# A change to a kernel

A Trainium2 kernel in Tile. Each change is traced through the code before it is run; then its result is given, and at the end why.

## The reference

~~~python
import jax, jax.numpy as jnp
from jax import lax
import numpy as np
D_MODEL = 1024
BATCH = 1
SEQ = 1024
DEPTH = 1
MIX_WIDTH = D_MODEL
CONV_WIDTH = MIX_WIDTH // 2
CONV_GROUPS = 8
CONV_K = 3
RET_WIDTH = MIX_WIDTH - CONV_WIDTH
RET_HEADS = 4
RET_HEAD_DIM = RET_WIDTH // RET_HEADS
RET_CHUNK = 128
ROPE_BASE = 10000.0
D_FF = 4 * D_MODEL
NORM_EPS = 1e-6
IN_COLS = 3 * CONV_WIDTH + 4 * RET_WIDTH
kernel_name = "hymba_conv_retention_hybrid"
def rms_norm(x, g, eps=NORM_EPS):
    xf = x.astype(jnp.float32)
    y = xf * lax.rsqrt(jnp.mean(xf * xf, axis=-1, keepdims=True) + eps)
    return (y * g.astype(jnp.float32)).astype(x.dtype)
def group_rms_norm(x, g, n_groups, eps=NORM_EPS):
    shp = x.shape
    xg = x.reshape(shp[:-1] + (n_groups, shp[-1] // n_groups)).astype(jnp.float32)
    y = xg * lax.rsqrt(jnp.mean(xg * xg, axis=-1, keepdims=True) + eps)
    return (y.reshape(shp) * g.astype(jnp.float32)).astype(x.dtype)
def rotary(x, positions):
    half = x.shape[-1] // 2
    inv_freq = 1.0 / (ROPE_BASE ** (jnp.arange(half, dtype=jnp.float32) / half))
    ang = positions.astype(jnp.float32)[:, None] * inv_freq[None, :]
    cos = jnp.cos(ang)[None, :, None, :].astype(x.dtype)
    sin = jnp.sin(ang)[None, :, None, :].astype(x.dtype)
    x1, x2 = x[..., :half], x[..., half:]
    return jnp.concatenate([x1 * cos - x2 * sin, x2 * cos + x1 * sin], axis=-1)
def causal_dwconv3(u, w):
    up = jnp.pad(u, ((0, 0), (CONV_K - 1, 0), (0, 0)))
    s = u.shape[1]
    return up[:, 0:s] * w[0] + up[:, 1:s + 1] * w[1] + up[:, 2:s + 2] * w[2]
def chunkwise_retention(q, k, v):
    b, s, h, d = q.shape
    nc = s // RET_CHUNK
    dt = q.dtype
    to_chunks = lambda t: t.reshape(b, nc, RET_CHUNK, h, d).transpose(0, 3, 1, 2, 4)
    qc, kc, vc = to_chunks(q), to_chunks(k), to_chunks(v)
    log_gamma = jnp.log(1.0 - 2.0 ** (-5.0 - jnp.arange(h, dtype=jnp.float32)))
    idx = jnp.arange(RET_CHUNK, dtype=jnp.float32)
    diff = idx[:, None] - idx[None, :]
    intra_decay = jnp.where(diff[None] >= 0,
                            jnp.exp(log_gamma[:, None, None] * jnp.maximum(diff, 0.0)[None]),
                            0.0).astype(dt)
    zeta = jnp.exp(log_gamma[:, None] * (RET_CHUNK - 1 - idx)[None]).astype(dt)
    xi = jnp.exp(log_gamma[:, None] * (idx + 1.0)[None]).astype(dt)
    chunk_decay = jnp.exp(log_gamma * RET_CHUNK).astype(dt)
    scores = jnp.einsum('bhncd,bhnmd->bhncm', qc, kc) * intra_decay[None, :, None]
    o_intra = jnp.einsum('bhncm,bhnme->bhnce', scores, vc)
    kv = jnp.einsum('bhnmd,bhnme->nbhde', kc * zeta[None, :, None, :, None], vc)
    def step(state, kv_n):
        new_state = chunk_decay[None, :, None, None] * state + kv_n
        return new_state, state
    _, s_prev = lax.scan(step, jnp.zeros_like(kv[0]), kv)
    o_cross = jnp.einsum('bhncd,nbhde->bhnce', qc * xi[None, :, None, :, None], s_prev)
    o = o_intra + o_cross
    return o.transpose(0, 2, 3, 1, 4).reshape(b, s, h, d)
def hybrid_mixer(u, w_in, conv_w, conv_norm_g, ret_norm_g, w_out):
    b, s, _ = u.shape
    z = u @ w_in
    c0 = 3 * CONV_WIDTH
    cb, cc, ch = jnp.split(z[..., :c0], 3, axis=-1)
    rq, rk, rv, rg = jnp.split(z[..., c0:], 4, axis=-1)
    y_conv = cb * causal_dwconv3(cc * ch, conv_w)
    y_conv = group_rms_norm(y_conv, conv_norm_g, CONV_GROUPS)
    positions = jnp.arange(s)
    q = rotary(rq.reshape(b, s, RET_HEADS, RET_HEAD_DIM), positions)
    k = rotary(rk.reshape(b, s, RET_HEADS, RET_HEAD_DIM), positions) * (RET_HEAD_DIM ** -0.5)
    v = rv.reshape(b, s, RET_HEADS, RET_HEAD_DIM)
    o = chunkwise_retention(q, k, v).reshape(b, s, RET_WIDTH)
    y_ret = group_rms_norm(o, ret_norm_g, RET_HEADS) * jax.nn.silu(rg)
    return jnp.concatenate([y_conv, y_ret], axis=-1) @ w_out
def sq_relu_mlp(u, w_up, w_down):
    hdn = jax.nn.relu(u @ w_up)
    return (hdn * hdn) @ w_down
def setup_inputs(seed: int = 0) -> dict:
    key = jax.random.key(seed)
    ks = jax.random.split(key, 11)
    f32 = jnp.float32
    x = jax.random.normal(ks[0], (BATCH, SEQ, D_MODEL), f32)
    norm1_g = 1.0 + 0.05 * jax.random.normal(ks[1], (D_MODEL,), f32)
    w_in = jax.random.normal(ks[2], (D_MODEL, IN_COLS), f32) * D_MODEL ** -0.5
    conv_w = jax.random.normal(ks[3], (CONV_K, CONV_WIDTH), f32) * CONV_K ** -0.5
    conv_norm_g = 1.0 + 0.05 * jax.random.normal(ks[4], (CONV_WIDTH,), f32)
    ret_norm_g = 1.0 + 0.05 * jax.random.normal(ks[5], (RET_WIDTH,), f32)
    w_out = jax.random.normal(ks[6], (MIX_WIDTH, D_MODEL), f32) * MIX_WIDTH ** -0.5
    norm2_g = 1.0 + 0.05 * jax.random.normal(ks[7], (D_MODEL,), f32)
    w_up = jax.random.normal(ks[8], (D_MODEL, D_FF), f32) * D_MODEL ** -0.5
    w_down = jax.random.normal(ks[9], (D_FF, D_MODEL), f32) * D_FF ** -0.5
    final_norm_g = 1.0 + 0.05 * jax.random.normal(ks[10], (D_MODEL,), f32)
    return {"x": x, "norm1_g": norm1_g, "w_in": w_in, "conv_w": conv_w,
            "conv_norm_g": conv_norm_g, "ret_norm_g": ret_norm_g, "w_out": w_out,
            "norm2_g": norm2_g, "w_up": w_up, "w_down": w_down,
            "final_norm_g": final_norm_g}
def reference(x, norm1_g, w_in, conv_w, conv_norm_g, ret_norm_g, w_out,
              norm2_g, w_up, w_down, final_norm_g):
    h = x
    for _ in range(DEPTH):
        h = h + hybrid_mixer(rms_norm(h, norm1_g), w_in, conv_w, conv_norm_g, ret_norm_g, w_out)
        h = h + sq_relu_mlp(rms_norm(h, norm2_g), w_up, w_down)
    return rms_norm(h, final_norm_g)
_drawn_inputs = setup_inputs
def setup_inputs(seed=0):
    import zlib
    import numpy as np
    out = dict(_drawn_inputs(seed))
    spreads = {}
    factors = {'ret_norm_g': 3.195, 'conv_norm_g': 2.812}
    for name, (base, spread) in spreads.items():
        noise = np.random.default_rng([zlib.crc32(name.encode()), seed]).standard_normal(out[name].shape)
        drawn = base * np.exp(spread * noise) if base else spread * noise
        out[name] = __import__('jax').numpy.asarray(drawn.astype(out[name].dtype))
    for name, factor in factors.items():
        out[name] = (out[name] * factor).astype(out[name].dtype)
    return out
~~~

## The kernel

This version passes the check below. Lines that stand in the diff are not repeated here, as marked.

~~~python
from contextlib import ExitStack
import numpy as np
import concourse.bass as bass
import concourse.tile as tile
from concourse import mybir
from concourse.masks import make_identity
from concourse._compat import with_exitstack
F32 = mybir.dt.float32
F32R = mybir.dt.float32r
AF = mybir.ActivationFunctionType
ALU = mybir.AluOpType
PSUM = bass.MemoryType.PSUM
P = 128
D = 1024
T = 1024
H = 512
KT = D // P
# ... lines 18 to 25 stand in the diff
@with_exitstack
def hybrid_layer(
    ctx: ExitStack,
    tc: tile.TileContext,
    xT: bass.AP,
    w_in: bass.AP,
    w_v: bass.AP,
    w_out: bass.AP,
    w_up: bass.AP,
    w_down: bass.AP,
    small: bass.AP,
    rope: bass.AP,
    decay: bass.AP,
    zeta: bass.AP,
    outT: bass.AP,
):
    nc = tc.nc
    act, dve, pool = nc.scalar, nc.vector, nc.gpsimd
# ... lines 44 to 51 stand in the diff
    xp = mixer.enter_context(tc.tile_pool(name="xp", bufs=1))
    ctx.enter_context(tc.manual_schedule())
    n_ = [0]
    def nm(s):
        n_[0] += 1
        return f"{s}{n_[0]}"
    def unit(dt=F32, s="u"):
# ... lines 59 to 66 stand in the diff
        return ap.bitcast(F32)
    hs = [slice(0, H), slice(H, T)]
    sm = cp.tile([P, NSMALL], F32, name="sm")
    nc.sync.dma_start(sm, small)
    xt = [unit(s="xt") for _ in range(KT)]
    wv = [unit(s="wv") for _ in range(KT // 2)]
    for k in range(KT):
        nc.sync.dma_start(xt[k][:, hs[0]], xT[k * P : (k + 1) * P, hs[0]])
# ... lines 75 to 114 stand in the diff
    blkr = xp.tile([P, P], F32R, name="blkr")
    dve.tensor_copy(blkr, blk)
    ident = xp.tile([P, P], F32, name="ident")
    make_identity(nc, ident)
    def split_scaled(src, g, sl, hi, lo):
        act.activation(hi[:, sl], src[:, sl], AF.Copy, scale=g)
        dve.scalar_tensor_tensor(
            lo[:, sl], src[:, sl], g, f32(hi[:, sl]), ALU.mult, ALU.subtract
        )
    def add_square(ssq, src, sl, first):
        if first:
            act.square(ssq[:, sl], src[:, sl])
        else:
            t = tmp()
            n = sl.stop - sl.start
            act.square(t[:, :n], src[:, sl])
            pool.tensor_add(ssq[:, sl], ssq[:, sl], t[:, :n])
    uh = [unit(F32R, "uh") for _ in range(KT)]
# ... lines 133 to 140 stand in the diff
            if half == 0:
                vs = hs[k % 2]
# ... lines 143 to 149 stand in the diff
    nc.sync.dma_start(zxt, zeta)
    ropes = [unit(s="rope") for _ in range(6)]
    for i, t in enumerate(ropes):
        nc.sync.dma_start(t, rope[i])
    def rnorm_tokens(ssq_, sl, R, pool_=pr):
        n = sl.stop - sl.start
        b = bank(pool_)
        nc.tensor.matmul(b[:, :n], ones, ssq_[:, sl], start=True, stop=True)
        t = tmp()
        act.activation(t[:, :n], b[:, :n], AF.Sqrt, bias=eps, scale=1.0 / D)
        dve.reciprocal(R[:, sl], t[:, :n])
    v = [unit(s="v") for _ in range(NC_ // 2)]
    rtok = cp.tile([P, NC_], F32, name="rtok")
    zr = xp.tile([P, NH, NC_], F32, name="zr")
    for half in range(2):
        vb = [bank(pr if half else pm) for _ in range(4)]
        for k in range(KT):
            vs = hs[k % 2]
            for a, b in ((uh, vh), (uh, vl), (ul, vh)):
                for i in range(4):
                    tsl = slice((half * 4 + i) * P, (half * 4 + i + 1) * P)
                    nc.tensor.matmul(
                        vb[i],
                        a[k][:, tsl],
                        b[k // 2][:, vs],
                        start=(k == 0 and a is uh and b is vh),
                        stop=(k == KT - 1 and a is ul),
                    )
            if half == 1 and k == 3:
                for sl in hs:
                    rnorm_tokens(ssq, sl, R, pm)
                for i in (0, 1, 4, 5, 2, 3):
                    pool.tensor_mul(ropes[i], ropes[i], R)
                for c, sl in ((0, hs[0]), (4, hs[1])):
                    t = tmp().rearrange("p (a b) -> p a b", b=P)
                    dve.tensor_mul(
                        t,
                        R[:, sl].rearrange("p (a b) -> p a b", b=P),
                        ident[:, None, :].to_broadcast([P, 4, P]),
                    )
                    dve.reduce_sum(rtok[:, c : c + 4], t, axis=mybir.AxisListType.X)
                for h in range(NH):
                    dve.tensor_scalar_mul(zr[:, h, :], rtok, zxt[:, h : h + 1])
# ... lines 193 to 215 stand in the diff
    asked, begun, ending, y_ends = [], [], [], []
    def begin():
        while asked and 2 * len(begun) + len(ending) < 4:
            y, w, inv_n, done = asked.pop(0)
            sq = tmp()
            sh, slo = (xp.tile([P, H], F32R, tag="s", name=nm("s"), bufs=4) for _ in range(2))
            act.square(sq, y)
            act.copy(sh, sq)
            dve.tensor_sub(slo, sq, f32(sh))
            begun.append((w, sh, slo, inv_n, done))
    def sums():
        for w, sh, slo, inv_n, done in begun:
            b = bank(pr)
            nc.tensor.matmul(b, w, sh, start=True, stop=False)
            nc.tensor.matmul(b, w, slo, start=False, stop=True)
            rt = xp.tile([P, H], F32, tag="s", name=nm("r"), bufs=4)
            act.activation(rt, b, AF.Sqrt, bias=eps, scale=inv_n)
            ending.append((rt, done))
        begun.clear()
    def end():
        for rt, done in ending:
            dve.reciprocal(rt, rt)
        for rt, done in ending:
            done(rt)
        end_y()
        ending.clear()
    def put_y(idx, sl, yn):
        act.copy(y_h[idx][:, sl], yn)
        y_ends.append((y_l[idx][:, sl], yn, y_h[idx][:, sl]))
    def end_y():
        for lo, yn, hi in y_ends:
            dve.tensor_sub(lo, yn, f32(hi))
        y_ends.clear()
    def new_y(idx):
        if y_h[idx] is None:
            y_h[idx], y_l[idx] = unit(F32R, "yh"), unit(F32R, "yl")
    steps = []
    def step():
        while steps:
            try:
                next(steps[0])
                break
# ... lines 258 to 265 stand in the diff
        end()
    def rot_tiles(ct, st):
        ac, as_ = unit(s="ac"), unit(s="as")
        def evac_a(A):
            for half, sl in enumerate(hs):
                dve.tensor_mul(ac[:, sl], A[half], ct[:, sl])
                dve.tensor_mul(as_[:, sl], A[half], st[:, sl])
        tile_in(evac_a, True)
        q = [unit(s="q") for _ in range(2)]
        def evac(B):
            for half, sl in enumerate(hs):
                t2, t3 = tmp(), tmp()
                dve.tensor_mul(t2, B[half], st[:, sl])
                dve.tensor_mul(t3, B[half], ct[:, sl])
                lo_, up_ = slice(0, 64), slice(64, 128)
                pool.tensor_sub(q[0][lo_, sl], ac[lo_, sl], t2[lo_])
                dve.tensor_sub(q[1][lo_, sl], ac[up_, sl], t2[up_])
                dve.tensor_add(q[0][up_, sl], t3[lo_], as_[lo_, sl])
                pool.tensor_add(q[1][up_, sl], t3[up_], as_[up_, sl])
        tile_in(evac, True)
        return q
    o_n = {}
    def gate_tile(h):
        g = unit(s="g")
        def evac(z):
            new_y(4 + h)
            t = [tmp(), tmp()]
            for half, sl in enumerate(hs):
                dve.tensor_mul(t[half], z[half], R[:, sl])
                act.activation(g[:, sl], t[half], AF.Silu)
            for half, sl in enumerate(hs):
                dve.scalar_tensor_tensor(
                    t[half], g[:, sl], sm[:, RG + h : RG + h + 1], o_n[h][:, sl],
                    ALU.mult, ALU.mult,
                )
                put_y(4 + h, sl, t[half])
            end_y()
        tile_in(evac)
    def retention(p, q, k):
        h0 = 2 * p
        S = None
        pend = None
        o = [unit(s="o") for _ in range(2)]
        for c in range(NC_ + 1):
            new = None
            if c < NC_:
                sl = slice(c * P, (c + 1) * P)
                bs = bank(pr)
                for j in range(2):
                    nc.tensor.matmul(
                        bs[:, j * P : (j + 1) * P], k[j][:, sl], q[j][:, sl], start=True, stop=True
                    )
                kz = None
                if c < NC_ - 1:
                    bt = bank(pr)
                    for j in range(2):
                        nc.tensor.transpose(bt[:, j * P : (j + 1) * P], k[j][:, sl], ident)
                sc = xp.tile([P, 2 * P], F32, tag="h", name=nm("h"), bufs=4)
                dve.scalar_tensor_tensor(
                    sc, bs[:, : 2 * P], rtok[:, c : c + 1],
                    dec[:, h0 : h0 + 2, :].rearrange("p a b -> p (a b)"), ALU.mult, ALU.mult,
                )
                if c < NC_ - 1:
                    kz = xp.tile([P, 2 * P], F32, tag="h", name=nm("h"), bufs=4)
                    for j in range(2):
                        act.activation(
                            kz[:, j * P : (j + 1) * P],
                            bt[:, j * P : (j + 1) * P],
                            AF.Copy,
                            scale=zr[:, h0 + j, c : c + 1],
                        )
                new = (c, sc, kz)
            if pend is not None:
                pc, sc, kz = pend
                psl = slice(pc * P, (pc + 1) * P)
                vt = v[pc // 2]
                v0 = (pc % 2) * H + h0 * P
                bo = bank(pr)
                for j in range(2):
                    js = slice(j * P, (j + 1) * P)
                    vj = vt[:, v0 + j * P : v0 + (j + 1) * P]
                    nc.tensor.matmul(bo[:, js], vj, sc[:, js], start=True, stop=(S is None))
                    if S is not None:
                        nc.tensor.matmul(bo[:, js], S[:, js], q[j][:, psl], start=False, stop=True)
                if kz is not None:
                    bk = bank(pr)
                    for j in range(2):
                        js = slice(j * P, (j + 1) * P)
                        vj = vt[:, v0 + j * P : v0 + (j + 1) * P]
                        nc.tensor.matmul(bk[:, js], kz[:, js], vj, start=True, stop=True)
                for j in range(2):
                    act.copy(o[j][:, psl], bo[:, j * P : (j + 1) * P])
                if kz is not None:
                    Sn = xp.tile([P, 2 * P], F32, tag="S", name=nm("S"), bufs=2)
                    if S is None:
                        dve.tensor_copy(Sn, bk[:, : 2 * P])
                    else:
                        for j in range(2):
                            js = slice(j * P, (j + 1) * P)
                            dve.scalar_tensor_tensor(
                                Sn[:, js], S[:, js], gammas[h0 + j] ** P, bk[:, js], ALU.mult, ALU.add
                            )
                    S = Sn
                if pc % 4 == 3:
                    half = pc // 4
                    for j in range(2):
                        def done(rt, j=j, half=half):
                            pool.tensor_mul(o[j][:, hs[half]], o[j][:, hs[half]], rt)
                            o_n[h0 + j] = o[j]
                        asked.append((o[j][:, hs[half]], onesr, 1.0 / P, done))
            pend = new
            yield
    def conv_tiles(i):
        a, cv = unit(s="a"), unit(s="cv")
        w = [sm[:, CW + 3 * i + j : CW + 3 * i + j + 1] for j in range(3)]
        def evac_c(z):
            for half, sl in enumerate(hs):
                dve.tensor_mul(a[:, sl], z[half], R[:, sl])
        def evac_h(z):
            for half, sl in enumerate(hs):
                t = tmp()
                dve.tensor_mul(t, z[half], R[:, sl])
                pool.tensor_mul(a[:, sl], a[:, sl], t)
            for sl in hs:
                act.activation(cv[:, sl], a[:, sl], AF.Copy, scale=w[2])
                for j in (1, 2):
                    to = slice(max(sl.start, j), sl.stop)
                    dve.scalar_tensor_tensor(
                        cv[:, to], a[:, to.start - j : to.stop - j], w[2 - j], cv[:, to],
                        ALU.mult, ALU.add,
                    )
        def evac_b(z):
            new_y(i)
            for half, sl in enumerate(hs):
                t = tmp()
                dve.tensor_mul(t, z[half], R[:, sl])
                pool.tensor_mul(a[:, sl], t, cv[:, sl])
                def done(rt, sl=sl):
                    yn = tmp()
                    dve.scalar_tensor_tensor(
                        yn, a[:, sl], sm[:, CG + i : CG + i + 1], rt, ALU.mult, ALU.mult
                    )
                    put_y(i, sl, yn)
                asked.append((a[:, sl], blkr, 1.0 / 64, done))
        for evac in (evac_c, evac_h, evac_b):
            tile_in(evac)
    q0 = rot_tiles(ropes[0], ropes[1])
    k0 = rot_tiles(ropes[4], ropes[5])
    steps.append(retention(0, q0, k0))
    q1 = rot_tiles(ropes[2], ropes[3])
    k1 = rot_tiles(ropes[4], ropes[5])
    steps.append(retention(1, q1, k1))
    for i in range(4):
        conv_tiles(i)
    for h in range(NH):
        gate_tile(h)
    assert not (steps and next(steps[0], 1) is None) and not asked and not begun
# ... lines 423 to 489 stand in the diff
    ang = (np.arange(T, dtype=np.float32)[None, :] * inv[:, None]).astype(np.float64)
    cos, sin = (np.tile(f(ang), (2, 1)) for f in (np.cos, np.sin))
    lg = np.log(1.0 - 2.0 ** (-5.0 - np.arange(NH)))
    i = np.arange(P)
    xi = np.exp(lg[:, None] * (np.arange(T) % P + 1.0)[None])
    xi = [np.repeat(xi[2 * p : 2 * p + 2], half, axis=0) for p in range(2)]
    rope = np.stack([cos * xi[0], sin * xi[0], cos * xi[1], sin * xi[1], cos, sin])
    scale = P**-0.5
    decay = np.where(
        (i[None, :] >= i[:, None])[:, None, :],
        np.exp(lg[None, :] * (-1.0 - i)[:, None])[:, :, None] * scale,
        0.0,
    )
    zeta = np.exp(lg[None, :] * (P - 1.0 - i)[:, None]) * scale
    return [np.ascontiguousarray(a, np.float32) for a in (rope, decay, zeta)]
def kernel(x, norm1_g, w_in, conv_w, conv_norm_g, ret_norm_g, w_out, norm2_g, w_up, w_down,
           final_norm_g):
    import concourse.bacc as bacc
    from concourse.bass_utils import run_bass_kernel_spmd
    def arr(a):
# ... lines 510 to 518 stand in the diff
    for i in range(4):
        order += [H + i * P + r, 2 * H + i * P + r, i * P + r]
    half = np.arange(64)
    for base in (3 * H, 4 * H):
        for p in range(2):
            for part in range(2):
                order.append(
                    np.concatenate([base + (2 * p + j) * P + part * 64 + half for j in range(2)])
                )
    for i in range(4):
        order.append(6 * H + i * P + r)
    full = [i * P + r for i in range(KT)]
    wd = arr(w_down)
    small = np.concatenate(
        [
            cols(norm1_g, 8),
            cols(norm2_g, 8),
            cols(final_norm_g, 8),
            arr(conv_w).reshape(3, 4, P).transpose(2, 1, 0).reshape(P, 12),
            cols(conv_norm_g, 4),
            cols(ret_norm_g, 4),
        ],
        axis=1,
    )
# ... lines 543 to 553 stand in the diff
        "zeta": zeta,
    }
    arrays = {k: np.ascontiguousarray(a) for k, a in arrays.items()}
    nc = bacc.Bacc(
        "TRN2", target_bir_lowering=False, num_devices=1, dynamic_dma_scratch_size=1024
    )
    args = [
        nc.dram_tensor(k, a.shape, mybir.dt.from_np(a.dtype), kind="ExternalInput").ap()
        for k, a in arrays.items()
    ]
    args.append(nc.dram_tensor("outT", (D, T), F32, kind="ExternalOutput").ap())
    with tile.TileContext(nc) as tc:
        hybrid_layer(tc, *args)
    res = run_bass_kernel_spmd(nc, [arrays], core_ids=[0])
    return np.ascontiguousarray(res.results[0]["outT"].T)[None]
~~~

## The check

Each version is built for the chip and then run in the instruction-level simulator with its race detector on. The run must end, and the outputs must be finite and agree with the reference within bounds. A version can fail by a data race, a semaphore race, a deadlock, NaN or inf, wrong values, a read of memory that it has not written, or a refusal by the build. The simulator fills memory that was never written with NaN and refuses most reads of bytes that still belong to an earlier tile. Tile gives a tile its slot at its first write; tiles of one tag take their slots in the order in which the code first writes them, while other ready work may be reordered; a deadlock over slots is found when the kernel is built.

## Change 1, to the kernel above

~~~diff
--- before.py
+++ after.py
@@ -18,8 +18,11 @@
 FF = 4096
 NH = 4
 NC_ = T // P
-NBLK = FF // D
+HB = 512
+NBLK = FF // HB
+NP_ = FF // (2 * P)
 EPS = 1e-6
+BLOCKS = ("11", "12", "21", "22")
 G1, G2, GF, CW, CG, RG = 0, 8, 16, 24, 36, 40
 NSMALL = 44
 IN_ORDER = [12, 13, 16, 17, 14, 15, 18, 19] + list(range(12)) + [20, 21, 22, 23]
@@ -44,8 +47,9 @@
     gammas = [1.0 - 2.0 ** (-5.0 - h) for h in range(NH)]
     cp = ctx.enter_context(tc.tile_pool(name="cp", bufs=1))
     big = ctx.enter_context(tc.tile_pool(name="big", bufs=40))
-    wp = ctx.enter_context(tc.tile_pool(name="wp", bufs=2))
-    tp = ctx.enter_context(tc.tile_pool(name="tp", bufs=5))
+    rw = ctx.enter_context(tc.tile_pool(name="rw", bufs=4))
+    wp = ctx.enter_context(tc.tile_pool(name="wp", bufs=4))
+    tp = ctx.enter_context(tc.tile_pool(name="tp", bufs=6))
     pm = ctx.enter_context(tc.tile_pool(name="pm", bufs=4, space=PSUM))
     pr = ctx.enter_context(tc.tile_pool(name="pr", bufs=4, space=PSUM))
     mixer = ctx.enter_context(ExitStack())
@@ -59,8 +63,6 @@
         return big.tile([P, T], dt, tag="u", name=nm(s))
     def tmp():
         return tp.tile([P, H], F32, tag="t", name=nm("t"))
-    def whole(tag):
-        return cp.tile([P, T], F32, tag=tag, name=nm(tag))
     def bank(pool_=None):
         return (pool_ or pm).tile([P, H], F32, tag="b", name=nm("b"))
     def f32(ap):
@@ -75,40 +77,56 @@
         nc.sync.dma_start(wv[k // 2][:, hs[k % 2]], w_v[k * P : (k + 1) * P, :])
     for k in range(KT):
         nc.sync.dma_start(xt[k][:, hs[1]], xT[k * P : (k + 1) * P, hs[1]])
-    stream = [w_in[f] for f in IN_ORDER] + [w_out[i] for i in range(KT)]
-    for b in range(NBLK):
-        stream += [w_up[b * KT + f] for f in range(KT)]
-        stream += [w_down[b, i] for i in range(KT)]
-    raws, parts = [], []
-    def fetch_w():
-        if stream:
-            raw = wp.tile([P, KT, P], F32, tag="wr", name=nm("wr"))
-            nc.sync.dma_start(raw, stream.pop(0))
+    feed = []
+    for f in IN_ORDER:
+        feed += [(w_in[f, c], rw) for c in range(2)]
+    for half in range(2):
+        for i in range(KT):
+            feed += [(w_out[i, c], rw) for c in range(2)]
+    raws, plan, parts = [], [], []
+    def fetch():
+        if feed:
+            src, pool_ = feed.pop(0)
+            raw = pool_.tile([P, 4, P], F32, tag="r", name=nm("r"))
+            nc.sync.dma_start(raw, src)
             raws.append(raw)
-    def split_w(raw, hi, lo):
-        for c in (slice(0, 4), slice(4, 8)):
-            act.copy(hi[:, c, :], raw[:, c, :])
-            dve.tensor_sub(lo[:, c, :], raw[:, c, :], f32(hi[:, c, :]))
-    def prepare_w():
-        if raws:
-            if len(stream) + len(raws) < KT - 1:
-                hi = unit(F32R, "wdh").rearrange("p (a b) -> p a b", b=P)
-                lo = unit(F32R, "wdl").rearrange("p (a b) -> p a b", b=P)
-            else:
-                hi = wp.tile([P, KT, P], F32R, tag="wh", name=nm("wh"))
-                lo = wp.tile([P, KT, P], F32R, tag="wl", name=nm("wl"))
-            split_w(raws.pop(0), hi, lo)
-            parts.append((hi, lo))
-            fetch_w()
-    fetch_w()
-    fetch_w()
+    def take():
+        raw = raws.pop(0)
+        fetch()
+        return raw
+    def split_piece(raw):
+        hi = wp.tile([P, 4, P], F32R, tag="wh", name=nm("wh"))
+        lo = wp.tile([P, 4, P], F32R, tag="wl", name=nm("wl"))
+        act.copy(hi, raw)
+        dve.tensor_sub(lo, raw, f32(hi))
+        return hi, lo
+    staged = []
+    def stage(n=1):
+        for _ in range(n):
+            if plan:
+                src, split = plan.pop(0)
+                staged.append((src(), split))
+    def prepare(n=1):
+        for _ in range(n):
+            if not staged:
+                stage()
+            if staged:
+                src, split = staged.pop(0)
+                parts.append(split(src))
+                if deep:
+                    stage()
+    plain = (take, split_piece)
+    deep = []
+    plan += [plain] * len(feed)
+    for _ in range(3):
+        fetch()
     ones = cp.tile([P, P], F32, name="ones")
     dve.memset(ones, 1.0)
-    onesr = cp.tile([P, P], F32R, name="onesr")
+    onesr = xp.tile([P, P], F32R, name="onesr")
     dve.tensor_copy(onesr, ones)
     eps = cp.tile([P, 1], F32, name="eps")
     dve.memset(eps, EPS)
-    blk = xp.tile([P, P], F32, name="blk")
+    blk = tmp()[:, :P]
     dve.memset(blk, 0.0)
     dve.memset(blk[0:64, 0:64], 1.0)
     dve.memset(blk[64:128, 64:128], 1.0)
@@ -133,8 +151,8 @@
     ul = [unit(F32R, "ul") for _ in range(KT)]
     vh = [unit(F32R, "vh") for _ in range(KT // 2)]
     vl = [unit(F32R, "vl") for _ in range(KT // 2)]
-    ssq = whole("ssq")
-    R = whole("R")
+    ssq = xp.tile([P, T], F32, name="ssq")
+    R = xp.tile([P, T], F32, name="R")
     for half, sl in enumerate(hs):
         for k in range(KT):
             split_scaled(xt[k], sm[:, G1 + k : G1 + k + 1], sl, uh[k], ul[k])
@@ -143,7 +161,7 @@
                 act.copy(vh[k // 2][:, vs], wv[k // 2][:, vs])
                 dve.tensor_sub(vl[k // 2][:, vs], wv[k // 2][:, vs], f32(vh[k // 2][:, vs]))
             add_square(ssq, xt[k], sl, k == 0)
-    prepare_w()
+    prepare(2)
     dec = xp.tile([P, NH, P], F32, name="dec")
     nc.sync.dma_start(dec, decay)
     zxt = xp.tile([P, NH], F32, name="zxt")
@@ -193,23 +211,29 @@
         for i in range(4):
             c = half * 4 + i
             act.copy(v[c // 2][:, hs[c % 2]], vb[i])
-    prepare_w()
-    def project(w, rh, rl, segs=hs, korder=range(KT), mid={}):
-        hi, lo = w
-        out = [bank() for _ in segs]
-        ks = list(korder)
-        for n, k in enumerate(ks):
-            if n in mid:
-                mid[n]()
-            for j, (a, r) in enumerate(((hi, rh), (hi, rl), (lo, rh))):
-                for b, sl in zip(out, segs):
-                    nc.tensor.matmul(
-                        b[:, : sl.stop - sl.start],
-                        a[:, k, :],
-                        r[k][:, sl],
-                        start=(n == 0 and j == 0),
-                        stop=(n == len(ks) - 1 and j == 2),
-                    )
+    prepare(2)
+    def mm(piece, banks, rhs, start, stop, ks=range(4)):
+        hi, lo = piece
+        ops = [(a, r, k) for k in ks for a, r in ((hi, 0), (hi, 1), (lo, 0))]
+        for i, (a, r, k) in enumerate(ops):
+            for n, b in enumerate(banks):
+                nc.tensor.matmul(
+                    b, a[:, k, :], rhs(n, k)[r],
+                    start=(start and i == 0), stop=(stop and i == len(ops) - 1),
+                )
+    def project(rh, rl, half=(), mid=()):
+        out = [bank() for _ in hs]
+        for c in range(2):
+            mm(
+                parts.pop(0), out,
+                lambda n, k: (rh[4 * c + k][:, hs[n]], rl[4 * c + k][:, hs[n]]),
+                c == 0, c == 1,
+            )
+            if c == 0:
+                for f in half:
+                    f()
+        for f in mid:
+            f()
         return out
     y_h = [None] * KT
     y_l = [None] * KT
@@ -258,8 +282,8 @@
             except StopIteration:
                 steps.pop(0)
     def tile_in(evac, more=False):
-        z = project(parts.pop(0), uh, ul, mid={4: step, 7: sums} if more else {7: sums})
-        prepare_w()
+        z = project(uh, ul, [step] if more else [], [sums])
+        prepare(2)
         evac(z)
         step()
         begin()
@@ -423,67 +447,344 @@
     x2 = [unit(s="x2") for _ in range(KT)]
     for i in range(KT):
         nc.sync.dma_start(x2[i], xT[i * P : (i + 1) * P, :])
-    u2h = [unit(F32R, "u2h") for _ in range(KT)]
-    u2l = [unit(F32R, "u2l") for _ in range(KT)]
-    ssq2 = whole("ssq")
-    for i in range(KT):
-        z = project(parts.pop(0), y_h, y_l)
-        for half, sl in enumerate(hs):
-            dve.tensor_add(x2[i][:, sl], x2[i][:, sl], z[half])
-            split_scaled(x2[i], sm[:, G2 + i : G2 + i + 1], sl, u2h[i], u2l[i])
-            add_square(ssq2, x2[i], sl, i == 0)
-        prepare_w()
-    R2 = whole("R")
+    un = [None] * KT
     mixer.close()
-    def second_norm():
-        for sl in hs:
-            rnorm_tokens(ssq2, sl, R2)
+    hp = ctx.enter_context(tc.tile_pool(name="hp", bufs=4))
+    rv = ctx.enter_context(tc.tile_pool(name="rv", bufs=3))
+    st = ctx.enter_context(tc.tile_pool(name="st", bufs=2))
+    def square_into(ssq, src, first):
+        n = src.shape[-1]
+        if first:
+            act.square(ssq[:, :n], src)
+        else:
+            t = tmp()
+            act.square(t[:, :n], src)
+            pool.tensor_add(ssq[:, :n], ssq[:, :n], t[:, :n])
+    def rnorm(sums_, r):
+        n = r.shape[-1]
+        b = bank(pr)
+        for i, q in enumerate(sums_):
+            nc.tensor.matmul(b[:, :n], ones, q, start=(i == 0), stop=(i == len(sums_) - 1))
+        t = tmp()
+        act.activation(t[:, :n], b[:, :n], AF.Sqrt, bias=eps, scale=1.0 / D)
+        dve.reciprocal(r, t[:, :n])
+    U = {}
+    def put_hi(name, j, src):
+        u = unit(F32R, "U")
+        act.copy(u[:, :H], src)
+        U.setdefault(name, [None] * 4)[j] = (u[:, :H], u[:, H:])
+    def put_lo(name, j, src, eng=dve):
+        hi, lo = U[name][j]
+        eng.tensor_sub(lo, src, f32(hi))
+    def put_block(name, j, src):
+        put_hi(name, j, src)
+        put_lo(name, j, src)
+    r_half = [None, None]
+    def norm_half(half, ssq):
+        r_half[half] = ssq[:, :H]
+        rnorm([ssq[:, :H], ssq[:, H:]], r_half[half])
+    def normed(k, half, eng):
+        eng.tensor_mul(un[k][:, hs[half]], un[k][:, hs[half]], r_half[half])
+    def out_tile(i, half, ssq):
+        sl = hs[half]
+        b = bank()
+        for c in range(2):
+            mm(
+                parts.pop(0), [b],
+                lambda n, k: (y_h[4 * c + k][:, sl], y_l[4 * c + k][:, sl]),
+                c == 0, c == 1,
+            )
+        prepare(2)
+        dve.tensor_add(x2[i][:, sl], x2[i][:, sl], b)
+        if i < KT - 1:
+            square_into(ssq[:, :H], x2[i][:, sl], i == 0)
+        else:
+            act.square(ssq[:, H:], x2[i][:, sl])
+        if un[i] is None:
+            un[i] = unit(s="un")
+        act.activation(un[i][:, sl], x2[i][:, sl], AF.Copy, scale=sm[:, G2 + i : G2 + i + 1])
+    EARLY = 2
+    order0, order1 = (5, 6, 7, 4, 3), (1, 2, 5, 6, 7, 4, 3)
+    def pair_plan(p, order):
+        s_ = {}
+        def get(name):
+            if name not in s_:
+                s_[name] = take()
+            return s_[name]
+        def s1():
+            if "s1" not in s_:
+                a21, a22 = get("21"), get("22")
+                s_["s1"] = st.tile([P, 4, P], F32, tag="s", name=nm("s"))
+                pool.tensor_add(s_["s1"], a21, a22)
+            return s_["s1"]
+        def s2():
+            if "s2" not in s_:
+                s_["s2"] = s1()
+                pool.tensor_sub(s_["s2"], s_["s2"], get("11"))
+            return s_["s2"]
+        def s3():
+            pool.tensor_sub(get("21"), get("11"), get("21"))
+            return get("21")
+        def s4():
+            pool.tensor_sub(get("12"), get("12"), s2())
+            return get("12")
+        src = {
+            1: lambda: get("11"), 2: lambda: get("12"), 3: s4, 4: lambda: get("22"),
+            5: s1, 6: s2, 7: s3,
+        }
+        return [(src[n], split_piece) for n in order]
+    def feed_pair(p, names):
+        for n in names:
+            feed.append((w_up[p, BLOCKS.index(n)], rv if n in ("11", "12") else rw))
+    for p in range(EARLY):
+        feed_pair(p, ("11", "12"))
+        plan += [plain, plain]
+    for names in (("21", "22"), ("11",), ("12",)):
+        for p in range(EARLY):
+            feed_pair(p, names)
+    plan += [x for xs in zip(*(pair_plan(p, order0) for p in range(EARLY))) for x in xs]
     for b in range(NBLK):
-        hh, hl = [], []
-        for f in range(KT):
-            z = project(parts.pop(0), u2h, u2l, mid={6: second_norm} if b == 0 and f == 0 else {})
-            prepare_w()
-            th, tl = unit(F32R, "hh"), unit(F32R, "hl")
+        for p in (2 * b, 2 * b + 1):
+            if p >= EARLY:
+                feed_pair(p, ("11", "12", "21", "22"))
+                plan += pair_plan(p, order1)
+        if b < NBLK - 1:
+            feed += [(w_down[b, i], rw) for i in range(KT)]
+            plan += [plain] * KT
+    def last_piece(raw):
+        u = unit(F32R, "wd").rearrange("p (c a b) -> p c a b", a=4, b=P)
+        act.copy(u[:, 0], raw)
+        dve.tensor_sub(u[:, 1], raw, f32(u[:, 0]))
+        return u[:, 0], u[:, 1]
+    feed += [(w_down[NBLK - 1, i], rw) for i in range(KT)]
+    plan += [(take, last_piece)] * KT
+    for half in range(2):
+        ssq2 = hp.tile([P, T], F32, tag="u", name=nm("ssq"))
+        for i in range(KT):
+            if half == 1:
+                if i == 1:
+                    norm_half(0, ssq_first)
+                for j in ((), (0,), (1,), (2,), (3,), (4,), (5, 6), (7,))[i]:
+                    normed(j, 0, dve)
+                    put_block("11" if j < 4 else "21", j % 4, un[j][:, hs[0]])
+            out_tile(i, half, ssq2)
+        ssq_first = ssq2
+    deep.append(1)
+    stage(2)
+    hid = {}
+    def new_hid(p):
+        for m in (2 * p, 2 * p + 1):
+            hid[m] = (hp.tile([P, T], F32R, tag="u", name=nm("hh")), unit(F32R, "hl"))
+    def put_hid(m, half, c, soon=False):
+        hi, lo = (t[:, hs[half]] for t in hid[m])
+        if soon:
+            dve.scalar_tensor_tensor(c, c, 0.0, c, ALU.max, ALU.mult)
+        else:
+            act.activation(c, c, AF.Relu)
+            act.square(c, c)
+        act.copy(hi, c)
+        owed.append(lambda: dve.tensor_sub(lo, c, f32(hi)))
+    owed = []
+    def pay():
+        while owed:
+            owed.pop(0)()
+    def product(n):
+        name = {1: "11", 2: "21", 3: "22", 4: "t4", 5: "t1", 6: "t2", 7: "t3"}[n]
+        b = bank((pm, pr)[n % 2])
+        mm(parts.pop(0), [b], lambda _, k: U[name][k], True, True)
+        pay()
+        return b
+    def add(a, b):
+        t = tmp()
+        dve.tensor_add(t, a, b)
+        return t
+    def first_products(p):
+        b = product(1)
+        p1 = tmp()
+        act.copy(p1, b)
+        prepare()
+        b = product(2)
+        new_hid(p)
+        c = add(p1, b)
+        prepare()
+        put_hid(2 * p, 0, c)
+        return p1
+    class Pair:
+        def __init__(self, p, p1):
+            self.p, self.acc = p, p1
+        def go(self, n):
+            self.take(n, product(n))
+        def take(self, n, b):
+            p, acc = self.p, self.acc
+            ready = None
+            if n == 5:
+                self.b5 = b
+            if n in (6, 7, 4):
+                dve.tensor_add(acc, acc, b)
+            if n == 6:
+                self.u4 = add(acc, self.b5)
+            if n == 7:
+                ready = (2 * p + 1, 1, add(acc, self.b5))
+            if n == 3:
+                dve.tensor_add(self.u4, self.u4, b)
+                ready = (2 * p, 1, self.u4)
+            if n == 4:
+                ready = (2 * p + 1, 0, acc)
+            soon = p % 2 and n in (4, 3)
+            if not soon:
+                prepare()
+            if ready:
+                put_hid(*ready, soon)
+            if soon:
+                prepare()
+    early, sums2 = [], []
+    for p in range(EARLY):
+        b = product(1)
+        p1 = tmp()
+        act.copy(p1, b)
+        early.append(Pair(p, p1))
+        if p == 0:
+            norm_half(1, ssq2)
+            prepare()
+        b = product(2)
+        if p == 0:
+            prepare()
+        sums2.append((p, p1, b))
+    lo_, hi_ = hs
+    sums1 = []
+    def first_sums():
+        for p, p1, b in sums2:
+            new_hid(p)
+            sums1.append((2 * p, 0, add(p1, b)))
+    def t1():
+        for j in range(4):
+            normed(j, 1, dve)
+            pool.tensor_sub(un[j][:, lo_], un[j][:, hi_], un[j][:, lo_])
+            put_hi("t1", j, un[j][:, lo_])
+        for j in range(4):
+            normed(4 + j, 1, dve)
+            put_lo("t1", j, un[j][:, lo_])
+    def t2():
+        for j in range(4):
+            dve.tensor_sub(un[j][:, lo_], un[4 + j][:, hi_], un[j][:, lo_])
+            put_hi("t2", j, un[j][:, lo_])
+            if j:
+                put_lo("t2", j - 1, un[j - 1][:, lo_])
+        put_lo("t2", 3, un[3][:, lo_])
+    def t3():
+        for j in range(4):
+            pool.tensor_sub(un[j][:, hi_], un[4 + j][:, hi_], un[j][:, hi_])
+            put_block("t3", j, un[j][:, hi_])
+        for j in range(4):
+            pool.tensor_sub(un[4 + j][:, lo_], un[4 + j][:, lo_], un[j][:, lo_])
+    def t4():
+        for j in range(4):
+            put_block("t4", j, un[4 + j][:, lo_])
+            put_hi("22", j, un[4 + j][:, hi_])
+            put_lo("22", j, un[4 + j][:, hi_], pool)
+    t1()
+    prepare(2)
+    for n, then in ((5, t2), (6, t3), (7, t4), (4, None), (3, None)):
+        bs = [product(n) for _ in early]
+        if n == 6:
+            first_sums()
+        if then:
+            then()
+        pay()
+        for pair, b in zip(early, bs):
+            pair.take(n, b)
+        if n == 6:
+            for c in sums1:
+                put_hid(*c)
+    for b in range(NBLK):
+        for p in (2 * b, 2 * b + 1):
+            if p >= EARLY:
+                pair = Pair(p, first_products(p))
+                for n in order1[2:]:
+                    pair.go(n)
+        if b == NBLK - 1:
+            break
+        hk = [hid[4 * b + k] for k in range(4)]
+        def rhs(n, k):
+            return hk[k][0][:, hs[n]], hk[k][1][:, hs[n]]
+        for i in range(KT):
+            if i < 2:
+                if i == 0:
+                    ws = [parts.pop(0), parts.pop(0)]
+                    zs = [[bank(q) for _ in hs] for q in (pr, pm)]
+                    for w, z in zip(ws, zs):
+                        mm(w, z, rhs, True, False, (1, 3) if b == 0 else (0, 1, 3))
+                    pay()
+                mm(ws[i], zs[i], rhs, False, True, (0, 2) if b == 0 else (2,))
+                z = zs[i]
+            else:
+                z = [bank() for _ in hs]
+                mm(parts.pop(0), z, rhs, True, True)
+            prepare()
             for half, sl in enumerate(hs):
-                a = tmp()
-                act.activation(a, z[half], AF.Relu)
-                pool.tensor_mul(a, a, R2[:, sl])
-                s = tmp()
-                act.square(s, a)
-                dve.tensor_copy(th[:, sl], s)
-                dve.tensor_sub(tl[:, sl], s, f32(th[:, sl]))
-            hh.append(th)
-            hl.append(tl)
-        if b < NBLK - 1:
-            for i in range(KT):
-                z = project(parts.pop(0), hh, hl)
-                for half, sl in enumerate(hs):
-                    dve.tensor_add(x2[i][:, sl], x2[i][:, sl], z[half])
-                prepare_w()
+                dve.tensor_add(x2[i][:, sl], x2[i][:, sl], z[half])
+    hk = [hid[4 * b + k] for k in range(4)]
+    pay()
     wd = []
-    R3, ssq3 = whole("R"), whole("ssq")
-    def finish(sl):
-        rnorm_tokens(ssq3, sl, R3)
-        for i in range(KT):
-            dve.scalar_tensor_tensor(
-                x2[i][:, sl], x2[i][:, sl], sm[:, GF + i : GF + i + 1], R3[:, sl],
-                ALU.mult, ALU.mult,
-            )
-            nc.sync.dma_start(outT[i * P : (i + 1) * P, sl], x2[i][:, sl])
+    ssq3, R3 = unit(s="ssq"), unit(s="R3")
+    finishing = []
+    def finish(sl, sums_, out):
+        n = sl.stop - sl.start
+        G = T // n
+        rnorm(sums_, R3[:, sl])
+        r = R3[:, sl][:, None, :]
+        def scale(g, eng):
+            o3 = out[g].rearrange("p (a b) -> p a b", b=n)
+            eng.tensor_mul(o3, o3, r.to_broadcast([P, G, n]))
+            dst = outT[g * G * P : (g + 1) * G * P, sl].rearrange("(a p) b -> p a b", p=P)
+            nc.sync.dma_start(dst, o3)
+        finishing.extend(
+            lambda g=g: scale(g, pool if g == 1 else dve) for g in range(len(out))
+        )
     last = None
     for sl in (slice(0, 512), slice(512, 768), slice(768, 1024)):
         n = sl.stop - sl.start
+        G = T // n
+        out = []
         for i in range(KT):
             if len(wd) == i:
                 wd.append(parts.pop(0))
-            z = project(wd[i], hh, hl, segs=[sl])[0]
-            dve.tensor_add(x2[i][:, sl], x2[i][:, sl], z[:, :n])
-            add_square(ssq3, x2[i], sl, i == 0)
-            prepare_w()
-            if i == 1 and last:
-                finish(last)
-        last = sl
-    finish(last)
+            z = bank((pm, pr)[i % 2])[:, :n]
+            def rhs(_, k):
+                return hk[k][0][:, sl], hk[k][1][:, sl]
+            if n == H and i == 0:
+                mm(wd[0], [z], rhs, True, False, (0, 1))
+                wd.append(parts.pop(0))
+                z1 = bank(pr)
+                mm(wd[1], [z1], rhs, True, False, (0, 1))
+                mm(wd[0], [z], rhs, False, True, (3, 2))
+            elif n == H and i == 1:
+                z = z1
+                mm(wd[1], [z], rhs, False, True, (3, 2))
+            else:
+                mm(wd[i], [z], rhs, True, True)
+            prepare()
+            x = x2[i][:, sl]
+            dve.tensor_add(x, x, z)
+            if i < KT - 1:
+                square_into(ssq3[:, sl], x, i == 0)
+            else:
+                sq = tmp()[:, :n]
+                act.square(sq, x)
+            if i % G == 0:
+                out.append(unit(s="out"))
+            act.activation(
+                out[-1][:, (i % G) * n : (i % G + 1) * n], x, AF.Copy,
+                scale=sm[:, GF + i : GF + i + 1],
+            )
+            if i == 3 and last:
+                finish(*last)
+            elif finishing:
+                finishing.pop(0)()
+        last = (sl, [ssq3[:, sl], sq], out)
+    finish(*last)
+    while finishing:
+        finishing.pop(0)()
 def _constants():
     half = P // 2
     inv = np.float32(1) / (10000.0 ** (np.arange(half) / half)).astype(np.float32)
@@ -510,9 +811,9 @@
         return np.asarray(a)
     def cols(a, n):
         return arr(a).reshape(n, P).T
-    def tiles(w, order):
+    def pieces(w, order):
         w = arr(w)
-        return np.stack([w[:, o].reshape(-1, P, P).transpose(1, 0, 2) for o in order])
+        return np.stack([w[:, o].reshape(-1, 4, P, P).transpose(0, 2, 1, 3) for o in order])
     wi = arr(w_in)
     r = np.arange(P)
     order = []
@@ -543,11 +844,13 @@
     rope, decay, zeta = _constants()
     arrays = {
         "xT": arr(x)[0].T,
-        "w_in_t": tiles(wi, order),
+        "w_in_t": pieces(wi, order),
         "w_v": wi[:, 5 * H : 6 * H],
-        "w_out_t": tiles(w_out, full),
-        "w_up_t": tiles(w_up, [i * P + r for i in range(FF // P)]),
-        "w_down_t": np.stack([tiles(wd[b * D : (b + 1) * D], full) for b in range(FF // D)]),
+        "w_out_t": pieces(w_out, full),
+        "w_up_t": pieces(w_up, [i * P + r for i in range(FF // P)]).reshape(NP_, 4, P, 4, P),
+        "w_down_t": np.stack(
+            [pieces(wd[b * HB : (b + 1) * HB], full)[:, 0] for b in range(NBLK)]
+        ),
         "small": small,
         "rope": rope,
         "decay": decay,
~~~

### Trace

1. The diff, hunk by hunk.
- Constants: `HB`, `NBLK`=8, `NP_`=16, `BLOCKS`.
- Pools: `rw` 4, `wp` 4, `tp` 6; `whole` is removed.
- Feed: `feed`/`raws`/`plan`/`staged`/`parts` replace `stream`. Pieces are [P,4,P] (2048 B). `onesr`, `ssq` and `R` move to `xp`, and `blk` becomes a `tmp`.
- `mm`/`project`: two pieces per tile, and `prepare(2)`.
- Tail: `w_out` runs in two halves. `w_up` becomes seven products per pair (operand sums S1..S4 and t1..t4), using pools `hp` 4, `rv` 3, `st` 2. The last `w_down` block runs in three column segments.
- Host: `pieces` layouts for the weights.

2. Space, in bytes per partition. `big` 40×4096=163840, `rw` 8192, `wp` 2×4×2048=16384, `tp` 12288, `cp` 192+512+32+32=768: 201472. `xp`: `blkr`, `ident`, `onesr` 1536; "s" 8192; "h" 4096; "S" 2048; `dec` 2048; `zxt` 32; `zr` 128; `ssq`+`R` 8192: 26272. The first phase is 227744. After `mixer.close()`: `hp` 16384, `rv` 6144, `st` 4096 = 26624, total 228096. With 224 KiB active and `dynamic_dma_scratch_size=1024`, about 228,200 remain. Both phases fit, the second by only about 100 bytes.

3. Do mixer pieces match consumers? `feed` has 24×2 + 2×8×2 = 80 entries. Prepared: 4 before the tiles, 48 in 24 `tile_in` calls, 32 in 16 `out_tile` calls = 84. The surplus four are pieces 11, 12 of pairs 0 and 1, which is what `product(1)`, `product(2)` for p=0,1 pop. Four `wp` slots hold four parts, and each new split follows the matmuls that free its slot. The order agrees.

4. PSUM groups. `mm` starts at the first op with `start and i == 0` per bank, and `project` starts only at c=0 and stops at c=1. In `w_down`, `mm(w, z, rhs, True, False, (1, 3) ...)` opens two groups of two banks, all four in separate tiles; the later call with `False, True` finishes each. For b=0 the k sets are (1,3) and (0,2), otherwise (0,1,3) and (2,). Every k occurs once, so each sum is complete, and as the four are separate tiles, no group clears another's bits.

5. Products as algebra. t1=B12−B11, t2=B22−t1, t3=B22−B12, t4=B21−t2. S1=A21+A22, S2=S1−A11, S3=A11−A21, S4=A12−S2. `take`: acc=P1+P6; u4=acc+P5; after 7, acc+P5 gives the lower right; after 4, acc gives the lower left; u4+P3 gives the upper right. These are the right identities, provided product 5 receives S1 and product 6 receives S2.

6. Slots of `big` around `t4`. Before it: `x2` 8, `un` 4..7, five groups of U (11, 21, t1, t2, t3) 20, `hl` for m=0 and m=2 only, 34 in all. Each j adds two and frees one `un`: the peak is 39, the end 38. The two odd-m `hl` tiles bring it to 40 exactly. Does it lock? No: 40 slots exist, and `hl` for later pairs waits on the down products, which come earlier on PE.

7. `tp`, six slots. Early: two accumulators, two `first_sums`, two `u4` = six held at n=6. The two new ones at n=7 need the `first_sums` tiles back. Their last readers are the `owed` subtractions, and `pay()` inside `product(7)` issues them before `pair.take(7, b)`. That closes it.

8. Raw slots. Early raws come in feed order 21,22 (p0), 21,22 (p1), 11, 11, 12, 12. The zipped `pair_plan` calls `get` in the same order. The fourth `rv` load waits for p0's 11, whose last reader S3 needs only earlier loads. Later pairs load 11,12,21,22, and `order1` asks for 11 (1), 12 (2), then 21,22 (5). The names match the bytes, and no loop over the sync queue appears.

9. In-place operand sums: is S1 split before S2 overwrites it? `s2` does `s_["s2"] = s1()` and then `pool.tensor_sub(s_["s2"], s_["s2"], get("11"))`, so S1 and S2 are one tile. The overwrite happens when `stage` calls `src()`, while the split happens later, in `prepare`. The distance is set by `deep.append(1)` and `stage(2)`: `staged` was empty, so it holds 2. Each `prepare` pops one, splits it, then stages one, leaving 2 again.

Early, interleaved: `staged`=[p0 S1, p1 S1]. The first `prepare` splits p0 S1, then stages p0 S2. The second splits p1 S1, then stages p1 S2. The pair's own S1 is always split first, so pairs 0 and 1 are right.

10. The same question for p=2, where the plan after eight plain `w_down` entries is 1,2,5,6,7,4,3 with no second pair between. Run `prepare`:
- `staged`=[1,2]: pop 1, split A11, stage 5. S1 is written to the `st` tile. `staged`=[2,5].
- pop 2, split A12, stage 6. `src()` calls `s2`, and Pool writes S1−A11 into that same tile. `staged`=[5,6].
- pop 5: `split(src)` with `src` the same tile object. `act.copy(hi, raw)` and the subtraction read S2.
- pop 6: reads S2 again.

Does anything keep a copy of S1? `staged.append((src(), split))` stores the tile, not its data, and there is no other `st.tile` for the pair. Could the depth have dropped to 1? `stage` adds one whenever `plan` is non-empty, and the plan still holds p3 and beyond. Tile orders the accesses as the code issues them, so the split simply follows Pool's overwrite: no race, no unwritten bytes.

11. Size of the effect. For pairs 2..15, product 5 is (S1−A11)·t1, so P5 lacks A11·t1. P5 enters `u4` and `add(acc, self.b5)`, that is, columns 512..1023 of both hidden tiles of 14 of the 16 pairs. A11·t1 is a product over 512 inputs, of the same order as the hidden values themselves. After squared relu and `w_down`, the second half of the sequence is plainly off.

12. The other places, briefly. S3 in place on 21: S1 has read 21 by then. S4 in place on 12: item 2 was split several prepares before. `last_piece` units for the last block find U groups 11, 21 and t1 free after pair 15's first three products. Pool reads only SBUF in the new lines, and `dve.tensor_add(t, a, b)` has at most one PSUM input. `finish` runs once `ssq3` and `sq` are written.

13. Weighing. The space margin is thin but sums under the limit, and no slot cycle was found. The overwrite of S1 before its split follows on every schedule from the code's own order, and it gives finite but wrong hidden values. The forecast is wrong values.

Verdict before the run: it gives wrong values (chance of passing: 4 in 100).

### Result

The version gave wrong values.

~~~text
output 0 (1, 1024, 1024): relative error 3.415e-01 (under 2e-2 is asked for); farthest at (0, 586, 784): -0.009230435825884342 for -2.4516842365264893
~~~

## Trying a fix

Steps 9 to 11 found this fault. The message's token 586 lies in the half 512..1023 that step 11 names, and 3.415e-01 against 2e-2 fits fourteen spoiled pairs. S1 must stay intact until its split, without another `st` slot.

~~~diff
--- before.py
+++ after.py
@@ -520,10 +520,15 @@
         def s2():
             if "s2" not in s_:
-                s_["s2"] = s1()
-                pool.tensor_sub(s_["s2"], s_["s2"], get("11"))
+                s1()
+                a11, a21 = get("11"), s3()
+                pool.tensor_sub(a11, get("22"), a21)
+                s_["s2"] = a11
             return s_["s2"]
         def s3():
-            pool.tensor_sub(get("21"), get("11"), get("21"))
-            return get("21")
+            if "s3" not in s_:
+                a11, a21 = get("11"), get("21")
+                pool.tensor_sub(a21, a11, a21)
+                s_["s3"] = a21
+            return s_["s3"]
         def s4():
             pool.tensor_sub(get("12"), get("12"), s2())
~~~

S3 replaces A21 after S1 has read it, and S2 = A22 - S3 replaces A11 after its split, so S1 survives. No space is added. The new risk is that the `rv` slot of 11 is held until S4; the load waiting for it comes after the 12 which that S4 needs, so no cycle appears. A second value fault, hidden by the first, is the remaining doubt. Chance of passing: 88 in 100.

The patched version passed the check.

The run confirms that S1 now survives until its split, and that the longer hold on the `rv` slot locks nothing; the patched version was not run on a chip. The patch cures the fault and keeps all seven products. It gives up an earlier release: the 11 tile now stays in use until S4 has read S2 from it. The forecast's "after its split" holds for pairs 2 to 15; the 11 tile that pairs 0 and 1 load again is not split as A11.

## Why change 1 failed

A tile put into `staged` is a reference, not a copy. Tile keeps the accesses to it in the order in which the code issues them, so a split issued after an overwrite reads the new bytes, and no race shows. Bytes that a staged split or another operation still needs may be overwritten only by code issued after that read, or by the reading operation itself where it is the last to need them.

Before the change `prepare_w` split a tile straight from `raws`, and no operand sum was written over it. A chip running that order would compute the same wrong product (not run).

The trace in hindsight. The forecast of wrong values was right. Step 10 decided it: `staged` holds [5,6], with S2 already written over S1, before 5 is split. Step 9 rightly cleared pairs 0 and 1, and step 11 named the half of the sequence in which the worst value lies. The failing run ended with finite values, which settles for this version the doubts over space, slots and deadlock in steps 2, 6, 7 and 8. The patched version passed, so no second fault stood behind the first.

To carry over. When operands are built in place ahead of their use, list the stage and split calls in order at the real look-ahead depth, once per plan order: an interleaved order can hide an overwrite that the plain order exposes.
